# A change to a kernel

A Trainium2 kernel in Tile. Each change is traced through the code before it is run; then its result is given, and at the end why.

## The inputs

From the reference program:

~~~python
D_MODEL = 1024
BATCH = 1
SEQ = 256
DEPTH = 1
HEAD_DIM = 64
N_HEADS = 4
BRANCH_W = N_HEADS * HEAD_DIM
N_BRANCH = 4
Q_BLOCK = 128
CMP_BLOCK = 32
SEL_BLOCK = 64
SEL_TOPK = 16
NSA_WINDOW = 512
SWA_WINDOW = 128
SWA_KV_HEADS = 2
RET_CHUNK = 128
RMS_EPS = 1e-6
LN_EPS = 1e-5
NEG_INF = -1e30
TINY = 1e-30
FORCED_SCORE = 1e4
IN_WIDTHS = (
    BRANCH_W, 6 * HEAD_DIM, 3 * N_HEADS, BRANCH_W,
    BRANCH_W, SWA_KV_HEADS * HEAD_DIM, SWA_KV_HEADS * HEAD_DIM, BRANCH_W,
    BRANCH_W, BRANCH_W, BRANCH_W, BRANCH_W,
    BRANCH_W, BRANCH_W, BRANCH_W, BRANCH_W,
)
IN_W = sum(IN_WIDTHS)
IN_OFFSETS = tuple(int(v) for v in np.cumsum(IN_WIDTHS)[:-1])
DEPTH_2 = 2
N_A_LAYERS = DEPTH_2 // 2
N_B_LAYERS = DEPTH_2 - N_A_LAYERS
CONV_WIDTH = 31
DIFF_HEADS = 8
DIFF_HEAD_DIM = 64
DIFF_V_DIM = 2 * DIFF_HEAD_DIM
ROT_DIM = DIFF_HEAD_DIM // 4
ROPE_THETA = 500000.0
MEM_TOKENS = 256
MEM_HEADS = 4
MEM_HEAD_DIM = D_MODEL // MEM_HEADS
SUBLN_EPS = 1e-5
def setup_inputs(seed=0):
    out = dict(first_inputs(seed))
    for name, value in second_inputs(seed + 1).items():
        if name != "x":
            out[name + "_2"] = value
    return out
def setup_inputs(seed=0):
    import zlib
    import numpy as np
    out = dict(_drawn_inputs(seed))
    spreads = {}
    factors = {'b_ada': 3.063,
     'norm_g': 3.098,
     'cmp_pos': 8.0,
     'sink': 8.0,
     'norm_mix_2': 3.468,
     'norm_mem_2': 8.0,
     'norm_ffn_2': 3.117,
     'norm_final_2': 2.963,
     'conv_b_pw1_2': 5.93,
     'conv_ln_g_2': 2.907,
     'conv_ln_b_2': 5.5,
     'conv_b_pw2_2': 3.209,
     'kv_norm_2': 4.857,
     'diff_lambda_k1_2': 4.685,
     'diff_lambda_k2_2': 5.248,
     'diff_subln_g_2': 6.195}
    for name, (base, spread) in spreads.items():
        noise = np.random.default_rng([zlib.crc32(name.encode()), seed]).standard_normal(out[name].shape)
        drawn = base * np.exp(spread * noise) if base else spread * noise
        out[name] = jnp.asarray(drawn.astype(out[name].dtype))
    for name, factor in factors.items():
        out[name] = (out[name] * factor).astype(out[name].dtype)
    return out
~~~

## The kernel

This version passes the check below. Parts that the changes do not touch are left out, as marked.

~~~python
import math
from contextlib import ExitStack
import numpy as np
import concourse.bass as bass
import concourse.tile as tile
from concourse import mybir
F32 = mybir.dt.float32
F32R = mybir.dt.float32r
I32 = mybir.dt.int32
AF = mybir.ActivationFunctionType
ALU = mybir.AluOpType
AX = mybir.AxisListType
PSUM = bass.MemoryType.PSUM
P = 128
D = 1024
S = 256
HID = 2816
UW = 2048
TINY = 1e-30
NEG = -8e30
LAMBDA_INIT = 0.8 - 0.6 * math.exp(-0.3)
A_Q, A_KV, A_G, A_Z = 0, 256, 640, 652
B_Q, B_K, B_V, B_Z = 908, 1164, 1292, 1420
C_Q, C_K, C_V, C_Z = 1676, 1932, 2188, 2444
D_Q, D_K, D_V, D_Z = 2700, 2956, 3212, 3468
def _cols(*spans):
    return np.concatenate([np.arange(a, a + n) for a, n in spans])
def _win_blocks():
    return [
        ("aq", _cols((A_Q, 256)), 8),
        ("akv", _cols((A_KV + 128, 64), (A_KV + 256, 64), (A_KV, 128)), 8),
        ("dv", _cols((D_V, 256), (A_G, 12)), 4),
        ("v", _cols((A_KV + 192, 64), (A_KV + 320, 64), (B_V, 128), (C_V, 256)), 4),
        ("bq", _cols((B_Q, 64), (B_Q + 128, 64), (B_Q + 64, 64), (B_Q + 192, 64)), 8),
        ("bkck0", _cols((B_K, 128), (C_K, 128)), 8),
        ("ck1cq0", _cols((C_K + 128, 128), (C_Q, 128)), 8),
        ("cq1dk0", _cols((C_Q + 128, 128), (D_K, 128)), 8),
        ("dk1dq0", _cols((D_K + 128, 128), (D_Q, 128)), 8),
        ("dq1", _cols((D_Q + 128, 128)), 8),
        ("zab", _cols((A_Z, 256), (B_Z, 256)), 4),
        ("zcd", _cols((C_Z, 256), (D_Z, 256)), 4),
    ]
_START = "mmm" + "am" * 8 + "mm"
_GATE_AT = "dv"
N_EARLY = _START.count("m")
def _units():
    u = []
    def fm(key, mat, n, cols=None):
        for j in range(0, n, 256):
            u.append((f"{key}{j // 256}", mat, cols, 0, 8, j, min(256, n - j)))
    def tm(key, mat, n, cols=None, nw=512):
        for j in range(0, n, nw):
            for k in range(2):
                u.append((f"{key}{j // nw}k{k}", mat, cols, 4 * k, 4, j, min(nw, n - j)))
    mem = []
    for i in range(2):
        mem += [(f"mv{i}_{n}k{k}", f"mem_w_v{i}", None, 4 * k, 4, 512 * n, 512) for n in range(2) for k in range(2)]
        mem += [(f"mk{i}_{j}", f"mem_w_k{i}", None, 0, 8, 256 * j, 256) for j in range(4)]
    ada = [(f"ada{n}k{k}", "w_ada", None, 4 * k, 4, 512 * n, 512) for n in range(6) for k in range(2)]
    for kind in _START:
        u.append(mem.pop(0) if kind == "m" else ada.pop(0))
    for name, cols, kc in _win_blocks():
        if name == _GATE_AT:
            u += ada
        if kc == 8:
            fm(name, "w_in", len(cols), cols)
        else:
            tm(name, "w_in", len(cols), cols)
    todo = [(i, n) for i in range(4) for n in range(2)]
    br = [(f"br{i}_{n}", f"w_br{i}", None, 0, 2, 512 * n, 512) for i, n in todo]
    for k, (i, n) in enumerate(todo):
        u += [(f"mg{i}_{n}k{h}", f"w_merge{i}", None, 4 * h, 4, 512 * n, 512) for h in range(2)]
        if k > 1:
            u.append(br[k - 2])
    u += br[6:]
    tm("wo", "w_out", D)
    for j in range(4):
        u.append((f"pwa{j}", "w_pw1", None, 0, 8, 256 * j, 256))
        u.append((f"pwg{j}", "w_pw1", None, 0, 8, D + 256 * j, 256))
    u += mem
    tm("pwo", "w_pw2", D)
    def mem_ffn(i):
        tm(f"mq{i}_", f"mem_w_q{i}", D)
        tm(f"mo{i}_", f"mem_w_o{i}", D)
        for j in range(HID // 256):
            u.append((f"fg{i}_{j}", f"ffn_w_gate{i}", None, 0, 8, 256 * j, 256))
            u.append((f"fu{i}_{j}", f"ffn_w_up{i}", None, 0, 8, 256 * j, 256))
            u.append((f"fd{i}_{j}", f"ffn_w_down{i}", None, 2 * j, 2, 0, D))
    mem_ffn(0)
    tm("dk", "diff_w_k", D)
    tm("dqs", "diff_w_q", D)
    tm("dvs", "diff_w_v", D)
    tm("dos", "diff_w_o", D)
    mem_ffn(1)
    return u
UNITS = _units()
UIDX = {u[0]: i for i, u in enumerate(UNITS)}
_COLS = [("c", 8), ("b_ada", 24), ("norm_g", 8), ("b_pw1", 16), ("b_dw", 8), ("w_dw", 256),
# ... lines 99 to 101 left out
COFF, NCOL = {}, 0
# ... lines 103 to 105 left out
_ROWS = ["final_g", "norm_final", "b_pw2", "small"]
ROFF = {n: i for i, n in enumerate(_ROWS)}
_TABS = [("ident", 128), ("cau", 256), ("strict", 128), ("cmpb", 64), ("cmpm", 16), ("invf", 8), ("eye32", 32)]
TOFF, NTAB = {}, 0
# ... lines 110 to 112 left out
def _tables():
# ... lines 114 to 129 left out
    tab["eye32"] = 0.5 * np.tile(np.eye(32), (4, 1))
# ... lines 131 to 139 left out
def _fm(v):
    return np.asarray(v).reshape(-1, P).T
def _arrays(inp):
# ... lines 143 to 149 left out
    for i in range(2):
        for n in ("mem_w_q", "mem_w_k", "mem_w_v", "mem_w_o", "ffn_w_gate", "ffn_w_up", "ffn_w_down"):
            mats[f"{n}{i}"] = g[f"{n}_2"][i]
    w = np.zeros((len(UNITS), P, UW), np.float32)
    for i, (_, m, cols, k0, kc, n0, nw) in enumerate(UNITS):
        a = mats[m][k0 * P:(k0 + kc) * P]
# ... lines 156 to 178 left out
    memt = g["mem_2"][0].reshape(2, P, 8, P).transpose(3, 0, 2, 1).reshape(P, UW)
# ... lines 180 to 184 left out
def body(ctx, tc, a, out, dbg=None):
    nc = tc.nc
    dbg = dbg or {}
    V, A, T, SY = nc.vector, nc.scalar, nc.tensor, nc.sync
    cp = ctx.enter_context(tc.tile_pool(name="cp", bufs=1))
    ring = ctx.enter_context(tc.tile_pool(name="ring", bufs=1))
    acts = ctx.enter_context(tc.tile_pool(name="acts", bufs=1))
    sm = ctx.enter_context(tc.tile_pool(name="sm", bufs=3))
    pm = ctx.enter_context(tc.tile_pool(name="pm", bufs=4, space=PSUM))
    pa = ctx.enter_context(tc.tile_pool(name="pa", bufs=4, space=PSUM))
    dr = ctx.enter_context(tc.tile_pool(name="dr", bufs=1, space=bass.MemoryType.DRAM))
    uid = [0]
    def nm(s):
        uid[0] += 1
        return f"{s}_{uid[0]}"
    def tl(pool, tag, w, bufs=1, dt=F32):
        return pool.tile([P, w], dt, tag=tag, name=nm(tag), bufs=bufs)
    def smt(tag, w, bufs=3):
        return sm.tile([P, w], F32, tag=tag, name=nm(tag), bufs=bufs)
    def mmp():
        return pm.tile([P, 512], F32, tag="mm", name=nm("mm"))
    def atp():
        return pa.tile([P, 512], F32, tag="at", name=nm("at"))
    def dump(name, ap):
        if name in dbg:
            SY.dma_start(dbg[name], ap)
    tabs = cp.tile([P, NTAB], F32, name="tabs")
    cols = cp.tile([P, NCOL], F32, name="cols")
    srow = cp.tile([P, 320], F32, name="srow")
    x = cp.tile([P, 2, D], F32, name="x")
    def tab(n):
        return tabs[:, TOFF[n]:TOFF[n] + dict(_TABS)[n]]
    def col(n, i=0, w=1):
        return cols[:, COFF[n] + i:COFF[n] + i + w]
    ident = tab("ident")
    def bcrow(n):
        t = tl(sm, "bc", D, 2)
        SY.dma_start(t, a["rows"][ROFF[n]:ROFF[n] + 1, :].to_broadcast([P, D]))
        return t
    def raw_unit(key, parts=1):
        i = UIDX[key]
        kc, nw = UNITS[i][4], UNITS[i][6]
        t = tl(ring, "raw", UW, 3)
        step = kc * nw // parts
        for s in range(0, kc * nw, step):
            SY.dma_start(t[:, s:s + step], a["w"][i, :, s:s + step])
            if first:
                first.pop(0)()
        return t, kc, nw
    def split_into(hi, lo, src):
        A.copy(hi, src)
        V.tensor_tensor(lo, src, hi.bitcast(F32), ALU.subtract)
    first = []
    def unit(key, parts=1):
        t, kc, nw = raw_unit(key, parts)
        r = []
        step = D if kc == 8 or kc * nw == D else kc * nw // 2
        for s in range(0, kc * nw, step):
            hi, lo = tl(ring, "whi", D, 5, F32R), tl(ring, "wlo", D, 5, F32R)
            for s2 in range(0, step, 512):
                e2 = min(step, s2 + 512)
                split_into(hi[:, s2:e2], lo[:, s2:e2], t[:, s + s2:s + e2])
            r.append(tuple(z[:, :step].rearrange("p (k n) -> p k n", n=P if kc == 8 else nw) for z in (hi, lo)))
        return r
    def fmv(t):
        return t.rearrange("p (b k t) -> p b k t", b=2, k=8)
    def new_act():
        return fmv(tl(acts, "act", UW, 4, F32R)), fmv(tl(acts, "act", UW, 4, F32R))
    def to_fm(o, act, w):
        (xh, xl), (wh, wl) = act, w
        for k in range(8):
            for i, (w_, x_) in enumerate(((wh, xh), (wh, xl), (wl, xh))):
                T.matmul(o, w_[:, k, :], x_[:, :, k, :], start=k == 0 and i == 0, stop=k == 7 and i == 2)
    def to_tm(o, act, b, ws, nsl=slice(None)):
        xh, xl = act
        tot = sum(w[0].shape[1] for w in ws)
        k = 0
        for wh, wl in ws:
            for kk in range(wh.shape[1]):
                for i, (x_, w_) in enumerate(((xh, wh), (xl, wh), (xh, wl))):
                    T.matmul(o, x_[:, b, k, :], w_[:, kk, nsl], start=k == 0 and i == 0, stop=k == tot - 1 and i == 2)
                k += 1
    def tm_phase(key, act, fin, nb=2):
        for n in range(nb):
            ws = unit(f"{key}{n}k0") + unit(f"{key}{n}k1")
            nw = ws[0][0].shape[2]
            for b in range(2):
                p = mmp()
                to_tm(p[:, :nw], act, b, ws)
                fin(b, n, p)
    MAGIC = 0x5F3759DF - (1 << 22) - (1 << 31)
    def rsqrt(hv, n):
        y = smt(f"rsy{n}", n)
        t = smt(f"rst{n}", n)
        V.tensor_scalar(t.bitcast(I32), hv.bitcast(I32), 1, None, ALU.logical_shift_right)
        V.tensor_scalar(y.bitcast(I32), t.bitcast(I32), -1, MAGIC, ALU.mult, ALU.add)
        for i in range(3):
            if n == 1:
                V.scalar_tensor_tensor(t, y, hv, y, ALU.mult, ALU.mult)
            else:
                V.tensor_tensor(t, y, y, ALU.mult)
                V.tensor_tensor(t, t, hv, ALU.mult)
            y2 = smt(f"rsy{n}", n) if i < 2 else smt(f"rsr{n}", n, 6)
            V.scalar_tensor_tensor(y2, t, 1.5, y, ALU.subtract, ALU.mult)
            y = y2
        return y
    def transposes(srcs):
        p = atp()
        for c, s in enumerate(srcs):
            T.transpose(p[:, c * P:(c + 1) * P], s, ident)
        return p[:, :len(srcs) * P]
    def k_t(p):
        return p.rearrange("p (k t) -> p k t", t=P)
    def chunks(src, c0, n=4):
        return [src[:, (c0 + c) * P:(c0 + c + 1) * P] for c in range(n)]
    class Prep:
        def __init__(self, *gains):
            self.gains, self.acts, self.hv, self.r = gains, None, {}, [None, None]
        def part(self, b, n, stat=True):
            if self.acts is None:
                self.acts = [new_act() for _ in self.gains]
            xb = x[:, b, n * 512:n * 512 + 512]
            p = transposes(chunks(xb, 0))
            for (hi, lo), g in zip(self.acts, self.gains):
                for i in range(4):
                    c, sl = 4 * n + i, slice(i * P, i * P + P)
                    A.activation(hi[:, b, c, :], p[:, sl], AF.Copy, scale=g[:, c:c + 1])
                    V.scalar_tensor_tensor(lo[:, b, c, :], p[:, sl], g[:, c:c + 1], hi[:, b, c, :].bitcast(F32), ALU.mult, ALU.subtract)
            if stat:
                self.stat(b, n)
        def stat(self, b, n, eps=1e-6):
            ss, hv = smt("ss", 1), smt("hv", 1)
            A.activation(tl(sm, "junk", 512, 1), x[:, b, n * 512:n * 512 + 512], AF.Square, accum_out=ss)
            if n == 0:
                V.tensor_scalar(hv, ss, 0.5 / D, 0.5 * eps, ALU.mult, ALU.add)
                self.hv[b] = hv
            else:
                V.scalar_tensor_tensor(hv, ss, 0.5 / D, self.hv[b], ALU.mult, ALU.add)
                self.r[b] = rsqrt(hv, 1)
    def x_stat(b):
        q = Prep()
        q.stat(b, 0)
        q.stat(b, 1)
        return q.r[b]
    def over_partitions(r):
        t = tl(sm, "rbc", 256, 2)
        A.copy(t, transposes([z.to_broadcast([P, P]) for z in r]))
        return t
    def transposed(pool, pieces, bufs=3):
        r = []
        for s in range(0, len(pieces), 4):
            part = pieces[s:s + 4]
            p = transposes(part)
            t = tl(pool, "pt", 512, bufs)
            (A.copy if (s // 4) % 2 == 0 else V.tensor_copy)(t[:, :P * len(part)], p)
            r += chunks(t, 0, len(part))
        return r
    def fin_x(nxt, scale=0.5):
        def fin(b, n, p):
            nsl = slice(n * 512, n * 512 + 512)
            V.scalar_tensor_tensor(x[:, b, nsl], p, scale if isinstance(scale, float) else scale[b], x[:, b, nsl], ALU.mult, ALU.add)
            if nxt is not None:
                nxt.part(b, n)
        return fin
    X_AT = 8
    FMAX = -3.0e38
    kvd = [[dr.tile([P, UW], F32, name=f"kvd{i}{j}") for j in range(2)] for i in range(2)]
    rope = cp.tile([P, 2, 2, 8], F32, name="rope")
    lam = cp.tile([P, 1], F32, name="lam")
    subg = cp.tile([P, 1], F32, name="subg")
    gq = cp.tile([P, 8], F32, name="gq")
    early = ctx.enter_context(ExitStack())
    pz = early.enter_context(tc.tile_pool(name="pz", bufs=1))
    with tc.tile_pool(name="p0", bufs=1) as p0:
        memt = tl(p0, "memt", UW)
        mact = new_act()
        def mem_part(b, h):
            def load():
                o = b * D + 512 * h
                SY.dma_start(memt[:, o:o + 512], a["memt"][:, o:o + 512])
                sl = slice(4 * h, 4 * h + 4)
                split_into(mact[0][:, b, sl], mact[1][:, b, sl], fmv(memt)[:, b, sl])
            return load
        spills, late = [], []
        def mem_units():
            for i in range(2):
                vv = tl(p0, "kst", UW) if i else tl(pz, "mgd", UW)
                vvv = vv.rearrange("p (b n) -> p b n", b=2)
                for n in range(2):
                    ws = unit(f"mv{i}_{n}k0", 1 if i + n else 2)
                    yield
                    ws += unit(f"mv{i}_{n}k1", 1 if i + n else 2)
                    for b in range(2):
                        p = mmp()
                        to_tm(p, mact, b, ws)
                        A.copy(vvv[:, b, n * 512:n * 512 + 512], p)
                    if n == 1:
                        (spills.append if i == 0 else late.append)((kvd[i][1], vv))
                    yield
                for j in range(4):
                    u = unit(f"mk{i}_{j}")
                    if j % 2 == 0:
                        kT = tl(pz, "tm", D, 3)
                    p = mmp()
                    for jj in range(2):
                        to_fm(p[:, jj * 256:jj * 256 + 256], mact, u[jj])
                    o = j % 2 * 512
                    V.tensor_copy(kT[:, o:o + 512], p)
                    spills.append((kvd[i][0][:, 512 * j:512 * j + 512], kT[:, o:o + 512]))
                    yield
        mem_part(0, 0)()
        first += [mem_part(1, 0), mem_part(0, 1), mem_part(1, 1)]
        mem = mem_units()
        n0 = _START.index("a")
        for _ in range(n0):
            next(mem)
        SY.dma_start(cols, a["cols"])
        ct = smt("ct", 8)
        A.activation(ct, col("c", 0, 8), AF.Tanh, scale=0.5)
        V.scalar_tensor_tensor(ct, ct, 1.0, col("c", 0, 8), ALU.add, ALU.mult)
        csil = cp.tile([P, 8], F32, name="csil")
        V.tensor_copy(csil, ct)
        mod = cp.tile([P, 24], F32, name="mod")
        xT = tl(p0, "xT", UW)
        xTv = fmv(xT)
        pada = [None]
        def ada_unit(n, k2):
            t = raw_unit(f"ada{n}k{k2}")[0].rearrange("p (k n) -> p k n", k=4)
            if k2 == 0:
                pada[0] = atp()
# ... lines 415 to 417 left out
            if k2 == 1:
                rowt = tl(sm, "xs", 512, 3)
                A.copy(rowt, pada[0])
                p = transposes(chunks(rowt, 0))
                m4 = smt("m4", 4)
                V.tensor_reduce(m4, p.rearrange("p (c g i) -> p c g i", c=4, g=4)[:, :, :, 0], AX.X, ALU.add)
                V.scalar_tensor_tensor(mod[:, 4 * n:4 * n + 4], m4, 0.5, col("b_ada", 4 * n, 4), ALU.mult, ALU.add)
        def x_rows():
            for b in range(2):
                xs = tl(p0, "xn", D, 2)
                V.tensor_scalar(xs, x[:, b, :], x_stat(b), None, ALU.mult)
                for c0 in (0, 4):
                    A.copy(xTv[:, b, c0:c0 + 4, :], k_t(transposes(chunks(xs, c0))))
        def h_rows():
            gs = cp.tile([P, 8], F32, name="gs")
            V.scalar_tensor_tensor(gs, mod[:, 8:16], 1.0, col("norm_g", 0, 8), ALU.add, ALU.mult)
            for c in range(8):
                V.tensor_scalar(xTv[:, :, c, :], xTv[:, :, c, :], gs[:, c:c + 1], mod[:, c:c + 1], ALU.mult, ALU.add)
                if c % 2:
                    sl = slice(c - 1, c + 1)
                    for b in range(2):
                        split_into(hact[0][:, b, sl, :], hact[1][:, b, sl, :], xTv[:, b, sl, :])
        hact = new_act()
        ia = 0
        for i, kind in enumerate(_START[n0:]):
            if i == 1:
                SY.dma_start(tabs, a["tabs"])
            if i == X_AT:
                SY.dma_start(x.rearrange("p b n -> p (b n)"), a["x"])
                x_rows()
            if kind == "m":
                next(mem)
                continue
            ada_unit(ia // 2, ia % 2)
            ia += 1
            if ia == 8:
                h_rows()
        for o, i in late:
            SY.dma_start(o, i)
        dump("mod", mod)
        dump("h", xT)
        SY.dma_start(srow, a["rows"][ROFF["small"]:ROFF["small"] + 1, 0:320].to_broadcast([P, 320]))
        posi = cp.tile([P, 2], I32, name="posi")
        SY.dma_start(posi, a["posn"])
        posf = cp.tile([P, 2], F32, name="posf")
        V.tensor_copy(posf, posi)
        ang, turns = smt("ang", 16), smt("turns", 16)
        for b in range(2):
            V.tensor_scalar(ang[:, b * 8:b * 8 + 8], tab("invf"), posf[:, b:b + 1], None, ALU.mult)
        BIGC = float(1.5 * 2 ** 23)
        V.tensor_scalar(turns, ang, float(1.0 / (2 * math.pi)), BIGC, ALU.mult, ALU.add)
        V.tensor_scalar(turns, turns, BIGC, None, ALU.subtract)
        rest, left = 2 * math.pi, ang
        for bits in (7, 7, 7, None):
            if bits is None:
                c = float(np.float32(rest))
            else:
                q = 2.0 ** (math.floor(math.log2(rest)) - bits)
                c = math.floor(rest / q) * q
# ... lines 477 to 497 left out
    with tc.tile_pool(name="p1", bufs=1) as p1:
        nsat = tl(sm, "bc", D, 2)
        SY.dma_start(nsat, a["bias"][:, :D])
        nsab = nsat.rearrange("p (h k) -> p h k", h=4)
        f2 = lambda: tl(p1, "f2", 512, 5).rearrange("p (c t) -> p c t", c=2)
        qk = {}
        vt = p1.tile([P, 2, 512], F32, name="vt")
        dvt = p1.tile([P, 2, 268], F32, name="dvt")
        def fm_unit(key):
            p = mmp()
            for j, w in enumerate(unit(key + "0")):
                to_fm(p[:, j * 256:j * 256 + 256], hact, w)
            return p
        p = fm_unit("aq")
        qk["aq"] = f2()
        A.copy(qk["aq"].rearrange("p c t -> p (c t)"), p)
        p = fm_unit("akv")
        kw = qk["akw"] = f2()
        A.copy(kw[0:64, 0, :], p[0:64, 0:256])
        V.tensor_copy(kw[64:128, 1, :], p[64:128, 0:256])
        A.copy(kw[64:128, 0, :], p[0:64, 0:256])
        V.tensor_copy(kw[0:64, 1, :], p[64:128, 0:256])
        ac = tl(p1, "t2", 512, 5).rearrange("p (j c) -> p j c", c=16)
        V.memset(ac, 0.0)
        for hf in (slice(0, 64), slice(64, 128)):
            o = hf.start // 8
            V.tensor_tensor(ac[hf, :, o:o + 8].rearrange("p j c -> p c j"), p[hf, 256:512].rearrange("p (c j) -> p c j", c=8),
# ... lines 525 to 528 left out
        V.tensor_scalar(gq, mod[:, 16:24], 0.25, None, ALU.mult)
        tm_phase("dv", hact, lambda b, n, p: A.copy(dvt[:, b, :], p[:, :268]), 1)
        tm_phase("v", hact, lambda b, n, p: A.copy(vt[:, b, :], p), 1)
        p = atp()
        for i in range(4):
            w1 = tl(sm, "xs", 512, 3)
            SY.dma_start(w1, a["w1"][:, i * 512:i * 512 + 512])
            for j in range(8):
                T.matmul(p[:16, :64], ac[:, 8 * i + j, :], w1[:, j * 64:j * 64 + 64], start=i + j == 0, stop=i == 3 and j == 7)
        csa = tl(p1, "t2", 512, 5)
        csa, ct = csa[:, :64], csa[:, 64:128]
# ... lines 540 to 543 left out
        cs = p1.tile([P, 4, 32], F32, name="cs")
# ... lines 545 to 549 left out
        kc = p1.tile([P, 8], F32, name="kc")
# ... lines 551 to 553 left out
        vcbd = p1.tile([P, 256], F32, name="vcbd")
# ... lines 555 to 562 left out
        def fin_z(i):
            def fin(b, n, p):
                z = p1.tile([P, 512], F32, name=nm("z"))
                zt = tl(p1, "t2", 512, 5)
                A.activation(zt, p, AF.Tanh, scale=0.5)
                V.scalar_tensor_tensor(z, zt, 1.0, p, ALU.add, ALU.mult)
                sz[i][b], sz[i + 1][b] = z[:, :256], z[:, 256:]
            return fin
        tm_phase("zab", hact, fin_z(0), 1)
        tm_phase("zcd", hact, fin_z(2), 1)
        tg = p1.tile([P, 2, 12], F32, name="tg")
        A.activation(tg, dvt[:, :, 256:268], AF.Tanh, scale=0.5)
        yh, yl = (tl(acts, "act", UW, 4, F32R).rearrange("p (i b k t) -> p i b k t", i=4, b=2, k=2) for _ in range(2))
        def finish_branch(i, b, o, sc):
            y = tl(p1, "y", 256, 2)
            V.scalar_tensor_tensor(y, o, sc, sz[i][b], ALU.mult, ALU.mult)
            dump(f"y{i}{b}", y)
            split_into(yh[:, i, b], yl[:, i, b], k_t(transposes(chunks(y, 0, 2))))
        def t2():
            return tl(p1, "t2", 512, 5)
        def half(i):
            return slice(64 * i, 64 * i + 64)
        def nsa(b):
            nk = P * (b + 1)
            qs = slice(b * P, b * P + P)
            m, nmx, den = smt("m", 12), smt("nmx", 12), smt("den", 12)
            e = []
            pc = [atp(), atp()]
            for h in range(4):
                T.matmul(pc[h % 2][:, (h // 2) * 8:(h // 2) * 8 + 8], qk["aq"][half(h % 2), h // 2, qs], kc[half(h % 2), :])
            scv = smt("sc_", 32).rearrange("p (h j) -> p h j", h=4)
            cb = tab("cmpb").rearrange("p (b h j) -> p b h j", b=2, h=4)
            for hh in range(2):
                V.tensor_tensor(scv[:, hh::2, :], pc[hh][:, :16].rearrange("p (h j) -> p h j", h=2), cb[:, b, hh::2, :], ALU.add)
            mc = smt("mc", 4)
            V.tensor_reduce(mc, scv, AX.X, ALU.max)
            V.tensor_tensor(scv, scv, mc[:, :, None].to_broadcast([P, 4, 8]), ALU.subtract)
            ec = tl(p1, "ec", 128, 2)
            V.memset(ec, 0.0)
            ecv = ec.rearrange("p (h j) -> p h j", h=4)[:, :, 0:8]
            A.activation(ecv, scv, AF.Exp, scale=0.125)
            V.tensor_tensor(ecv, ecv, tab("cmpm").rearrange("p (b j) -> p b j", b=2)[:, b, None, :].to_broadcast([P, 4, 8]), ALU.mult)
            denv = den.rearrange("p (h r) -> p h r", h=4)
            V.tensor_reduce(denv[:, :, 0], ecv, AX.X, ALU.add)
            for h in range(4):
                p = atp()
                pv = p[:, :2 * nk].rearrange("p (r k) -> p r k", r=2)
                T.matmul(pv, qk["aq"][half(h % 2), h // 2, qs], kw[half(h % 2), :, :nk])
                sv = t2()[:, :2 * nk].rearrange("p (r k) -> p r k", r=2)
                for r in range(2):
                    V.tensor_tensor_reduce(out=sv[:, r], in0=pv[:, r], in1=nsab[:, h, 256 - nk:], scale=1.0, scalar=FMAX,
                                           op0=ALU.add, op1=ALU.max, accum_out=m[:, 3 * h + 1 + r:3 * h + 2 + r])
                V.tensor_scalar(nmx[:, 3 * h + 1:3 * h + 3], m[:, 3 * h + 1:3 * h + 3], -0.125, None, ALU.mult)
                for r in range(2):
                    i = 3 * h + 1 + r
                    A.activation(sv[:, r], sv[:, r], AF.Exp, bias=nmx[:, i:i + 1], scale=0.125, accum_out=den[:, i:i + 1])
                e.append(sv)
            rd, gsc = smt("rd", 12), smt("gsc", 12)
            V.tensor_scalar(rd, den, TINY, None, ALU.max)
            V.reciprocal(rd, rd)
            V.scalar_tensor_tensor(gsc, tg[:, b], 1.0, rd, ALU.add, ALU.mult)
            gv = gsc.rearrange("p (h r) -> p h r", h=4)
            V.tensor_tensor(ecv, ecv, gv[:, :, 0:1].to_broadcast([P, 4, 8]), ALU.mult)
            pct = tl(p1, "pct", P, 2)
            A.copy(pct, transposes([ec]))
            o = atp()
            T.matmul(o[:, :256], pct, vcbd, start=True, stop=False, skip_group_check=True)
            for h in range(4):
                for r in range(2):
                    i = 3 * h + 1 + r
                    V.tensor_scalar(e[h][:, r], e[h][:, r], gsc[:, i:i + 1], None, ALU.mult)
            todo = [(h, r, kb) for h in range(4) for r in range(2) for kb in range(b + 1)]
            pts = transposed(p1, [e[h][:, r, kb * P:(kb + 1) * P] for h, r, kb in todo])
            for n, ((h, r, kb), pt) in enumerate(zip(todo, pts)):
                T.matmul(o[:, half(h)], pt, vt[:, kb, half(r)], start=False, stop=n == len(todo) - 1, skip_group_check=True)
            finish_branch(0, b, o[:, :256], 0.5)
        def scores(qn, kn, b, half_of, chunk_of, kchunk_of):
            nk = P * (b + 1)
            ps, n, r = [atp(), atp()], [0, 0], []
            for h in range(4):
                hf = half_of(h)
                o = ps[hf][:, n[hf] * 256:n[hf] * 256 + nk]
                n[hf] += 1
                T.matmul(o, qk[qn][half(hf), chunk_of(h), b * P:b * P + P], qk[kn][half(hf), kchunk_of(h), :nk])
                r.append(o)
            return r
        def weigh(b, av, col_of):
            todo = [(h, kb) for h in range(4) for kb in range(b + 1)]
            pts = transposed(p1, [av[h][:, kb * P:(kb + 1) * P] for h, kb in todo])
            o = atp()
            for (h, kb), pt in zip(todo, pts):
                c = col_of(h)
                T.matmul(o[:, half(h)], pt, vt[:, kb, c:c + 64], start=kb == 0, stop=kb == b)
            return o[:, :256]
        def h_d(t):
            return t.rearrange("p (h d) -> p h d", d=64)
        def swa(b):
# ... lines 660 to 663 left out
            for h in range(4):
                s = t2()[:, :nk]
                V.tensor_tensor_reduce(out=s, in0=ps[h], in1=swab[:, h, 256 - nk:], scale=1.0, scalar=FMAX, op0=ALU.add,
                                       op1=ALU.max, accum_out=m[:, h:h + 1])
                e.append(s)
            V.scalar_tensor_tensor(m[:, 4:8], m[:, 0:4], 0.125, srow[:, 0:4], ALU.mult, ALU.max)
            V.tensor_scalar(nmx[:, 0:4], m[:, 4:8], -1.0, None, ALU.mult)
# ... lines 671 to 681 left out
        def stick(b):
# ... lines 683 to 685 left out
            for h in range(4):
# ... lines 687 to 697 left out
                V.scalar_tensor_tensor(t[:, 256:256 + nk], t[:, :nk], 1.0, sf[:, 1:nk + 1], ALU.add, ALU.mult)
                av.append(t[:, 256:256 + nk])
            finish_branch(2, b, weigh(b, av, lambda h: 256 + 64 * h), 0.5)
        def retention():
            dect = tl(sm, "bc", D, 2)
            SY.dma_start(dect, a["dec"])
            decv = dect.rearrange("p (h q) -> p h q", h=4)
            sd = {}
# ... lines 706 to 720 left out
                    for kb in range(b + 1):
                        q0 = (b - kb) * P
                        T.matmul(o[:, half(h)], sd[h, kb][:, q0:q0 + P], dvt[:, kb, half(h)], start=kb == 0, stop=kb == b)
                pv = h_d(o[:, :256])
                mu = smt("mu", 4)
                V.tensor_reduce(mu, pv, AX.X, ALU.add)
                V.tensor_scalar(mu, mu, 1.0 / 64, None, ALU.mult)
                xc = tl(p1, "ov", 256, 2)
                xv = h_d(xc)
                V.tensor_tensor(xv, pv, mu[:, :, None].to_broadcast([P, 4, 64]), ALU.subtract)
                sq = t2()[:, :256]
                A.activation(sq, xc, AF.Square)
                hv = smt("hv4", 4)
                V.tensor_reduce(hv, h_d(sq), AX.X, ALU.add)
                V.tensor_scalar(hv, hv, 0.5 / 64, 0.5e-5, ALU.mult, ALU.add)
                rs = rsqrt(hv, 4)
                V.tensor_tensor(xv, xv, rs[:, :, None].to_broadcast([P, 4, 64]), ALU.mult)
                finish_branch(3, b, xc, 1.0)
        for o, i in spills:
            SY.dma_start(o, i)
        nsa(1)
        nsa(0)
        swat = tl(sm, "bc", D, 2)
        SY.dma_start(swat, a["bias"][:, D:])
        swab = swat.rearrange("p (h k) -> p h k", h=4)
        def fm_pair(key, n0, c0, n1=None, c1=None):
            p = fm_unit(key)
            for n, c, j, cpy in ((n0, c0, 0, A.copy), (n1, c1, 1, V.tensor_copy)):
                if n:
                    if n not in qk:
                        qk[n] = f2()
                    cpy(qk[n][:, c, :], p[:, 256 * j:256 * j + 256])
        fm_pair("bq", "bq", 0, "bq", 1)
        fm_pair("bkck0", "bk", 0, "ck", 0)
        swa(1)
        swa(0)
        fm_pair("ck1cq0", "ck", 1, "cq", 0)
# ... lines 758 to 762 left out
        retention()
        mgd = tl(pz, "mgd", UW).rearrange("p (b n) -> p b n", b=2)
        tms = {}
        def merge_gate(i, n):
            ws = unit(f"mg{i}_{n}k0") + unit(f"mg{i}_{n}k1")
            tv = tms[i, n] = tl(pz, "tm", D, 3).rearrange("p (b n) -> p b n", b=2)
            for b in range(2):
                p = mmp()
                to_tm(p, hact, b, ws)
                A.activation(tv[:, b], p, AF.Tanh, scale=0.5)
        def project(i, n):
            w = unit(f"br{i}_{n}")
            nsl = slice(n * 512, n * 512 + 512)
            tv = tms.pop((i, n))
            for b in range(2):
                p = mmp()
                to_tm(p, (yh[:, i], yl[:, i]), b, w)
                if i == 0:
                    V.scalar_tensor_tensor(mgd[:, b, nsl], tv[:, b], 1.0, p, ALU.add, ALU.mult)
                else:
                    t = t2()
                    V.scalar_tensor_tensor(t, tv[:, b], 1.0, p, ALU.add, ALU.mult)
                    V.tensor_tensor(mgd[:, b, nsl], mgd[:, b, nsl], t, ALU.add)
        todo = [(i, n) for i in range(4) for n in range(2)]
        for k, (i, n) in enumerate(todo):
# ... lines 788 to 791 left out
        def merged(n):
            if gact[0] is None:
                gact[0] = new_act()
            for b in range(2):
                p = k_t(transposes(chunks(mgd[:, b, :], 4 * n)))
                split_into(gact[0][0][:, b, 4 * n:4 * n + 4, :], gact[0][1][:, b, 4 * n:4 * n + 4, :], p)
        project(*todo[6])
        merged(0)
        project(*todo[7])
        merged(1)
        dump("mgd", mgd)
        gateb = tl(pz, "tm", D, 3)
        for c0 in (0, 4):
            A.copy(gateb[:, c0 * P:(c0 + 4) * P], transposes([gq[:, c0 + c:c0 + c + 1].to_broadcast([P, P]) for c in range(4)]))
        def fin_out(b, n, p):
            nsl = slice(n * 512, n * 512 + 512)
            t = t2()
            V.tensor_tensor(t, p, gateb[:, nsl], ALU.mult)
            V.tensor_tensor(x[:, b, nsl], x[:, b, nsl], t, ALU.add)
            nxt.part(b, n)
        fgm = cp.tile([P, 8], F32, name="fgm")
# ... lines 813 to 818 left out
    rr = []
    for b in range(2):
        r1 = nxt.r[b]
        V.scalar_tensor_tensor(x[:, b, :], x[:, b, :], r1, fg, ALU.mult, ALU.mult)
        dump("x1", x)
        r = smt("r12", 1)
        V.tensor_tensor(r, r1, x_stat(b), ALU.mult)
        rr.append(r)
    rbc = over_partitions(rr)
    for b in range(2):
        V.tensor_tensor(x[:, b, :], x[:, b, :], bp, ALU.add)
    with tc.tile_pool(name="p2", bufs=1) as p2:
        bgh = p2.tile([P, 8], F32, name="bgh")
        V.tensor_scalar(bgh, col("b_pw1", 8, 8), 0.5, None, ALU.mult)
        us = [p2.tile([P, 2, 288], F32, name=f"u{i}") for i in range(2)]
        for u in us:
            V.memset(u[:, :, 0:30], 0.0)
            V.memset(u[:, :, 286:288], 0.0)
        memt = tl(p2, "memt", UW)
        SY.dma_start(memt, a["memt"])
        cacc = p2.tile([P, 8, 256], F32, name="cacc")
        eye32 = tab("eye32")[:, None, :].to_broadcast([P, 32, 32])
        for j in range(4):
            ua, ug = unit(f"pwa{j}"), unit(f"pwg{j}")
            for jj in range(2):
                c = 2 * j + jj
                p = mmp()
                to_fm(p[:, 0:256], hact, ua[jj])
                to_fm(p[:, 256:512], hact, ug[jj])
                t = tl(p2, "glu", 512, 2)
                V.tensor_tensor(t.rearrange("p (i t) -> p i t", i=2), p.rearrange("p (i t) -> p i t", i=2),
                                rbc[:, None, :].to_broadcast([P, 2, 256]), ALU.mult)
                A.activation(t[:, :256], t[:, :256], AF.Identity, bias=col("b_pw1", c))
                A.activation(t[:, 256:], t[:, 256:], AF.Tanh, bias=bgh[:, c:c + 1], scale=0.5)
                u = us[j % 2]
                V.scalar_tensor_tensor(u[:, jj, 30:286], t[:, 256:], 1.0, t[:, :256], ALU.add, ALU.mult)
            rep = p2.tile([P, 2, 4, 284], F32, tag="rep", name=nm("rep"), bufs=2)
            cuts = ((0, 2),) if j < 3 else ((0, 1), (1, 2))
            for c0, c1 in cuts:
                for s in range(4):
                    for g in range(4):
                        o, i = rep[32 * s:32 * s + 32, c0:c1, g], u[32 * g:32 * g + 32, c0:c1, s:s + 284]
                        if (s + g) % 4 == 3:
                            A.copy(o, i)
                        else:
                            V.tensor_copy(o, i)
            p = atp()
            for jj in range(2):
                c = 2 * j + jj
                wd = p2.tile([P, 8, 4, 32], F32, tag="wd", name=nm("wd"), bufs=2)
                V.tensor_tensor(wd.rearrange("p t g j -> p (t g) j"), eye32,
                                col("w_dw", 32 * c, 32)[:, :, None].to_broadcast([P, 32, 32]), ALU.mult)
                for t_ in range(8):
                    for g in range(4):
                        T.matmul(p[32 * g:32 * g + 32, 256 * jj:256 * jj + 256], wd[:, t_, g, :],
                                 rep[:, jj, g, 4 * t_:4 * t_ + 256], start=t_ == 0, stop=t_ == 7, skip_group_check=True,
                                 tile_position=(0, 32 * g))
                A.activation(cacc[:, c, :], p[:, 256 * jj:256 * jj + 256], AF.Identity, bias=col("b_dw", c))
        dump("cacc", cacc)
        lbh, lgh = smt("lbh", 8), smt("lgh", 8)
        V.tensor_scalar(lgh, col("ln_g", 0, 8), 0.5, None, ALU.mult)
        V.tensor_scalar(lbh, col("ln_b", 0, 8), 0.5, None, ALU.mult)
        sact = new_act()
        for b in range(2):
            pt = [transposes([cacc[:, c, b * P:b * P + P] for c in range(c0, c0 + 4)]) for c0 in (0, 4)]
            st, mv, hv, nb = smt("st", 12), smt("mv", 2), smt("hv", 1), smt("nb", 1)
            for i in range(2):
                V.bn_stats(st[:, 6 * i:6 * i + 6], pt[i])
            V.bn_aggr(mv, st)
            V.tensor_scalar(hv, mv[:, 1:2], 0.5, 0.5e-5, ALU.mult, ALU.add)
            rs = rsqrt(hv, 1)
            V.scalar_tensor_tensor(nb, mv[:, 0:1], -1.0, rs, ALU.mult, ALU.mult)
            v = tl(p2, "lnv", D, 2)
            for i in range(2):
                A.activation(v[:, i * 512:i * 512 + 512], pt[i], AF.Identity, bias=nb, scale=rs)
            for c0 in (0, 4):
                p = transposes(chunks(v, c0))
                t, z = tl(p2, "lnt", 512, 2), tl(p2, "lnz", 512, 2)
                for i in range(4):
                    c, sl = c0 + i, slice(i * P, i * P + P)
                    A.activation(t[:, sl], p[:, sl], AF.Tanh, bias=lbh[:, c:c + 1], scale=lgh[:, c:c + 1])
                    V.tensor_scalar(z[:, sl], p[:, sl], col("ln_g", c), col("ln_b", c), ALU.mult, ALU.add)
                V.scalar_tensor_tensor(z, t, 1.0, z, ALU.add, ALU.mult)
                split_into(sact[0][:, b, c0:c0 + 4, :], sact[1][:, b, c0:c0 + 4, :], k_t(z))
        for j in range(N_EARLY - 12, 4):
            w = raw_unit(f"mk1_{j}")[0].rearrange("p (j k n) -> p j k n", j=2, k=8)
            p = mmp()
            for jj in range(2):
                for k in range(8):
                    T.matmul(p[:, jj * 256:jj * 256 + 256], w[:, jj, k, :], fmv(memt)[:, :, k, :], start=k == 0, stop=k == 7)
            kT = tl(p2, "glu", 512, 2)
            V.tensor_copy(kT, p)
            SY.dma_start(kvd[1][0][:, 512 * j:512 * j + 512], kT)
        nxt = Prep(col("norm_mem0", 0, 8))
        tm_phase("pwo", sact, fin_x(nxt))
    dump("x2", x)
    def mem_attention(i, prep):
        with tc.tile_pool(name=f"pm{i}", bufs=1) as pp:
            kTt, vvt = tl(pp, "kT", UW), tl(pp, "vv", UW)
            SY.dma_start(kTt, kvd[i][0])
            SY.dma_start(vvt, kvd[i][1])
            kT = kTt.rearrange("p (c m) -> p c m", c=8)
            vv = vvt.rearrange("p (b n) -> p b n", b=2)
            hact, r = prep.acts[0], prep.r
            oact = []
            def heads(b, n, pq):
                if not oact:
                    oact.append(new_act())
                qt, qT, e = tl(pp, "qt", 512, 3), tl(pp, "qT", 512, 3), tl(pp, "e", 512, 3)
                A.activation(qt, pq, AF.Copy, scale=r[b])
                V.tensor_copy(qT, transposes(chunks(qt, 0)))
                nx, den, rd = smt("nx", 2), smt("den2", 2), smt("rd2", 2)
                p = atp()
                for h in range(2):
                    for c in range(2):
                        cc = 2 * h + c
                        T.matmul(p[:, h * 256:h * 256 + 256], qT[:, cc * P:cc * P + P], kT[:, 4 * n + cc, :], start=c == 0, stop=c == 1)
                V.tensor_reduce(nx, p.rearrange("p (h m) -> p h m", h=2), AX.X, ALU.max, negate=True)
                V.tensor_scalar(nx, nx, 0.0625, None, ALU.mult)
                for h in range(2):
                    hs = slice(h * 256, h * 256 + 256)
                    A.activation(e[:, hs], p[:, hs], AF.Exp, bias=nx[:, h:h + 1], scale=0.0625, accum_out=den[:, h:h + 1])
                V.reciprocal(rd, den)
                for h in range(2):
                    hs = slice(h * 256, h * 256 + 256)
                    V.tensor_scalar(e[:, hs], e[:, hs], rd[:, h:h + 1], None, ALU.mult)
                pts = transposed(pp, chunks(e, 0))
                p = atp()
                for c in range(4):
                    cc = 4 * n + c
                    for kb in range(2):
                        T.matmul(p[:, c * P:c * P + P], vv[:, kb, cc * P:cc * P + P], pts[2 * (c // 2) + kb], start=kb == 0, stop=kb == 1)
                split_into(oact[0][0][:, b, 4 * n:4 * n + 4, :], oact[0][1][:, b, 4 * n:4 * n + 4, :], k_t(p))
            tm_phase(f"mq{i}_", hact, heads)
            nxt = Prep(col(f"norm_ffn{i}", 0, 8))
            tm_phase(f"mo{i}_", oact[0], fin_x(nxt, 1.0))
        return nxt
    def ffn(i, prep, nxt):
        with tc.tile_pool(name=f"pf{i}", bufs=1) as pp:
# ... lines 958 to 960 left out
            for b in range(2):
                rh.append(smt("rh", 1))
                V.tensor_scalar(rh[b], r[b], 0.5, None, ALU.mult)
            acc = [[mmp(), mmp()] for _ in range(2)]
            nj = HID // 256
            def down(j, ud, hh, hl, blocks=(0, 1)):
                for b in blocks:
                    bs = slice(b * P, b * P + P)
                    for jj in range(2):
                        wh, wl = ud[jj]
                        for n in range(2):
                            nsl = slice(n * 512, n * 512 + 512)
                            for q, (h_, w_) in enumerate(((hh, wh), (hl, wh), (hh, wl))):
                                T.matmul(acc[b][n], h_[:, jj, bs], w_[:, 0, nsl], start=j + jj + q == 0,
                                         stop=j == nj - 1 and jj == 1 and q == 2)
            prev = None
            for j in range(nj):
                ug, uu = unit(f"fg{i}_{j}"), unit(f"fu{i}_{j}")
                hh, hl = (tl(pp, n, 512, 2, F32R).rearrange("p (c t) -> p c t", c=2) for n in ("hidh", "hidl"))
                for jj in range(2):
                    p = atp()
                    to_fm(p[:, 0:256], hact, ug[jj])
                    to_fm(p[:, 256:512], hact, uu[jj])
                    t, f = tl(pp, "ft", 256, 2), tl(pp, "ff", 256, 2)
                    V.tensor_tensor(f, p[:, 0:256], rbc, ALU.mult)
                    A.activation(t, f, AF.Tanh, scale=0.5)
                    V.scalar_tensor_tensor(f, t, 1.0, f, ALU.add, ALU.mult)
                    V.tensor_tensor(f, f, p[:, 256:512], ALU.mult)
                    split_into(hh[:, jj, :], hl[:, jj, :], f)
                if prev is not None and j < nj - 1:
                    down(*prev)
                    prev = None
                pend = ([prev] if prev else []) + [(j, unit(f"fd{i}_{j}"), hh, hl)]
                prev = pend[-1]
            for b in range(2):
# ... lines 996 to 999 left out
    def rotate(pool, t, b):
        tv = t.rearrange("p (g d) -> p g d", g=8)
        a1, a2 = tv[:, :, 0:8], tv[:, :, 8:16]
        cs_ = rope[:, 0, b, None, :].to_broadcast([P, 8, 8])
        sn_ = rope[:, 1, b, None, :].to_broadcast([P, 8, 8])
        w = [tl(pool, f"ro{k}", 64, 2).rearrange("p (g d) -> p g d", g=8) for k in range(4)]
        V.tensor_tensor(w[0], a1, cs_, ALU.mult)
        V.tensor_tensor(w[1], a2, sn_, ALU.mult)
        V.tensor_tensor(w[2], a1, sn_, ALU.mult)
        V.tensor_tensor(w[3], a2, cs_, ALU.mult)
        V.tensor_tensor(a1, w[0], w[1], ALU.subtract)
        V.tensor_tensor(a2, w[2], w[3], ALU.add)
    def diff_attention(prep, nxt):
        with tc.tile_pool(name="pd", bufs=1) as pp:
# ... lines 1014 to 1017 left out
            def side(dst, key, act, then):
                def fin(b, n, p):
                    t = tl(pp, "qt", 512, 4)
                    A.activation(t, p, AF.Copy, scale=r[b])
                    rotate(pp, t, b)
                    A.copy(dst[:, 4 * n:4 * n + 4, b * P:b * P + P], k_t(transposes(chunks(t, 0))))
                    if then is not None:
                        for h2 in (2 * n, 2 * n + 1):
                            pend[b, h2] = then(b, h2)
                tm_phase(key, act, fin)
# ... lines 1028 to 1090 left out
            def fin_v(b, n, p):
                A.activation(vs[:, b, n * 512:n * 512 + 512], p, AF.Copy, scale=r[b])
                outputs(b, n)
# ... lines 1094 to 1115 left out
def build(arrays, dbg=None):
    import concourse.bacc as bacc
    nc = bacc.Bacc("TRN2", target_bir_lowering=False, num_devices=1)
    a = {k: nc.dram_tensor(f"in_{k}", v.shape, mybir.dt.from_np(v.dtype), kind="ExternalInput").ap() for k, v in arrays.items()}
    out = nc.dram_tensor("out_0_dram", (1, S, D), F32, kind="ExternalOutput").ap()
    d = None
    if dbg:
        d = {k: nc.dram_tensor("dbg_" + k, s, F32, kind="ExternalOutput").ap() for k, s in dbg.items() if k != "stop"}
        d["stop"] = dbg.get("stop")
    with tile.TileContext(nc) as tc, ExitStack() as ctx:
        body(ctx, tc, a, out, d)
    return nc
def kernel(**inputs):
    from concourse.bass_utils import run_bass_kernel_spmd
    arrays = _arrays(inputs)
    nc = build(arrays)
    r = run_bass_kernel_spmd(nc, [{f"in_{k}": v for k, v in arrays.items()}], core_ids=[0])
    return r.results[0]["out_0_dram"]
~~~

## The check

Each version is built for the chip and then run in the instruction-level simulator with its race detector on. The run must end, and the outputs must be finite and agree with the reference within bounds. A version can fail by a data race, a semaphore race, a deadlock, NaN or inf, wrong values, a read of memory that it has not written, or a refusal by the build. The simulator fills memory that was never written with NaN and refuses most reads of bytes that still belong to an earlier tile. Tile gives a tile its slot at its first write; tiles of one tag take their slots in the order in which the code first writes them, while other ready work may be reordered; a deadlock over slots is found when the kernel is built.

## Change 1, to the kernel above

~~~diff
--- before.py
+++ after.py
@@ -40,9 +40,8 @@
         ("zab", _cols((A_Z, 256), (B_Z, 256)), 4),
         ("zcd", _cols((C_Z, 256), (D_Z, 256)), 4),
     ]
-_START = "mmm" + "am" * 8 + "mm"
+_START = "mmm" + "am" * 8 + "m"
 _GATE_AT = "dv"
-N_EARLY = _START.count("m")
 def _units():
     u = []
     def fm(key, mat, n, cols=None):
@@ -52,10 +51,11 @@
         for j in range(0, n, nw):
             for k in range(2):
                 u.append((f"{key}{j // nw}k{k}", mat, cols, 4 * k, 4, j, min(nw, n - j)))
-    mem = []
+    mv, mk = ([], []), ([], [])
     for i in range(2):
-        mem += [(f"mv{i}_{n}k{k}", f"mem_w_v{i}", None, 4 * k, 4, 512 * n, 512) for n in range(2) for k in range(2)]
-        mem += [(f"mk{i}_{j}", f"mem_w_k{i}", None, 0, 8, 256 * j, 256) for j in range(4)]
+        mv[i].extend((f"mv{i}_{n}k{k}", f"mem_w_v{i}", None, 4 * k, 4, 512 * n, 512) for n in range(2) for k in range(2))
+        mk[i].extend((f"mk{i}_{j}", f"mem_w_k{i}", None, 0, 8, 256 * j, 256) for j in range(4))
+    mem = mv[0] + mk[0] + mk[1] + mv[1]
     ada = [(f"ada{n}k{k}", "w_ada", None, 4 * k, 4, 512 * n, 512) for n in range(6) for k in range(2)]
     for kind in _START:
         u.append(mem.pop(0) if kind == "m" else ada.pop(0))
@@ -365,33 +365,35 @@
                 sl = slice(4 * h, 4 * h + 4)
                 split_into(mact[0][:, b, sl], mact[1][:, b, sl], fmv(memt)[:, b, sl])
             return load
-        spills, late = [], []
+        soon, late = [], []
         def mem_units():
-            for i in range(2):
-                vv = tl(p0, "kst", UW) if i else tl(pz, "mgd", UW)
-                vvv = vv.rearrange("p (b n) -> p b n", b=2)
-                for n in range(2):
-                    ws = unit(f"mv{i}_{n}k0", 1 if i + n else 2)
+            vv = tl(pz, "mgd", UW)
+            vvv = vv.rearrange("p (b n) -> p b n", b=2)
+            for n in range(2):
+                ws = unit(f"mv0_{n}k0", 1 if n else 2)
+                yield
+                ws += unit(f"mv0_{n}k1", 1 if n else 2)
+                for b in range(2):
+                    p = mmp()
+                    to_tm(p, mact, b, ws)
+                    A.copy(vvv[:, b, n * 512:n * 512 + 512], p)
+                yield
+            late.append((kvd[0][1], vv))
+            for q in range(4):
+                kT = tl(pz, "tm", D, 3) if q else tl(p0, "kst", D)
+                for jj in range(2):
+                    u = unit(f"mk{q // 2}_{2 * (q % 2) + jj}")
+                    p = mmp()
+                    for j in range(2):
+                        to_fm(p[:, j * 256:j * 256 + 256], mact, u[j])
+                    V.tensor_copy(kT[:, 512 * jj:512 * jj + 512], p)
+                    if q > 1 and jj == 0:
+                        for o, i in soon:
+                            SY.dma_start(o, i)
+                        soon.clear()
                     yield
-                    ws += unit(f"mv{i}_{n}k1", 1 if i + n else 2)
-                    for b in range(2):
-                        p = mmp()
-                        to_tm(p, mact, b, ws)
-                        A.copy(vvv[:, b, n * 512:n * 512 + 512], p)
-                    if n == 1:
-                        (spills.append if i == 0 else late.append)((kvd[i][1], vv))
-                    yield
-                for j in range(4):
-                    u = unit(f"mk{i}_{j}")
-                    if j % 2 == 0:
-                        kT = tl(pz, "tm", D, 3)
-                    p = mmp()
-                    for jj in range(2):
-                        to_fm(p[:, jj * 256:jj * 256 + 256], mact, u[jj])
-                    o = j % 2 * 512
-                    V.tensor_copy(kT[:, o:o + 512], p)
-                    spills.append((kvd[i][0][:, 512 * j:512 * j + 512], kT[:, o:o + 512]))
-                    yield
+                o = D * (q % 2)
+                (late if q else soon).append((kvd[q // 2][0][:, o:o + D], kT))
         mem_part(0, 0)()
         first += [mem_part(1, 0), mem_part(0, 1), mem_part(1, 1)]
         mem = mem_units()
@@ -452,8 +454,6 @@
             ia += 1
             if ia == 8:
                 h_rows()
-        for o, i in late:
-            SY.dma_start(o, i)
         dump("mod", mod)
         dump("h", xT)
         SY.dma_start(srow, a["rows"][ROFF["small"]:ROFF["small"] + 1, 0:320].to_broadcast([P, 320]))
@@ -736,7 +736,7 @@
                 rs = rsqrt(hv, 4)
                 V.tensor_tensor(xv, xv, rs[:, :, None].to_broadcast([P, 4, 64]), ALU.mult)
                 finish_branch(3, b, xc, 1.0)
-        for o, i in spills:
+        for o, i in late:
             SY.dma_start(o, i)
         nsa(1)
         nsa(0)
@@ -834,8 +834,6 @@
         for u in us:
             V.memset(u[:, :, 0:30], 0.0)
             V.memset(u[:, :, 286:288], 0.0)
-        memt = tl(p2, "memt", UW)
-        SY.dma_start(memt, a["memt"])
         cacc = p2.tile([P, 8, 256], F32, name="cacc")
         eye32 = tab("eye32")[:, None, :].to_broadcast([P, 32, 32])
         for j in range(4):
@@ -875,6 +873,13 @@
                                  tile_position=(0, 32 * g))
                 A.activation(cacc[:, c, :], p[:, 256 * jj:256 * jj + 256], AF.Identity, bias=col("b_dw", c))
         dump("cacc", cacc)
+        mact = new_act()
+        for b in range(2):
+            for h in range(2):
+                m = tl(p2, "glu", 512, 2)
+                SY.dma_start(m, a["memt"][:, D * b + 512 * h:D * b + 512 * h + 512])
+                sl = slice(4 * h, 4 * h + 4)
+                split_into(mact[0][:, b, sl], mact[1][:, b, sl], k_t(m))
         lbh, lgh = smt("lbh", 8), smt("lgh", 8)
         V.tensor_scalar(lgh, col("ln_g", 0, 8), 0.5, None, ALU.mult)
         V.tensor_scalar(lbh, col("ln_b", 0, 8), 0.5, None, ALU.mult)
@@ -900,15 +905,14 @@
                     V.tensor_scalar(z[:, sl], p[:, sl], col("ln_g", c), col("ln_b", c), ALU.mult, ALU.add)
                 V.scalar_tensor_tensor(z, t, 1.0, z, ALU.add, ALU.mult)
                 split_into(sact[0][:, b, c0:c0 + 4, :], sact[1][:, b, c0:c0 + 4, :], k_t(z))
-        for j in range(N_EARLY - 12, 4):
-            w = raw_unit(f"mk1_{j}")[0].rearrange("p (j k n) -> p j k n", j=2, k=8)
-            p = mmp()
-            for jj in range(2):
-                for k in range(8):
-                    T.matmul(p[:, jj * 256:jj * 256 + 256], w[:, jj, k, :], fmv(memt)[:, :, k, :], start=k == 0, stop=k == 7)
-            kT = tl(p2, "glu", 512, 2)
-            V.tensor_copy(kT, p)
-            SY.dma_start(kvd[1][0][:, 512 * j:512 * j + 512], kT)
+        for n in range(2):
+            ws = unit(f"mv1_{n}k0") + unit(f"mv1_{n}k1")
+            for b in range(2):
+                p = mmp()
+                to_tm(p, mact, b, ws)
+                v = tl(p2, "glu", 512, 2)
+                A.copy(v, p)
+                SY.dma_start(kvd[1][1][:, D * b + 512 * n:D * b + 512 * n + 512], v)
         nxt = Prep(col("norm_mem0", 0, 8))
         tm_phase("pwo", sact, fin_x(nxt))
     dump("x2", x)
~~~

### Trace

1. The diff, hunk by hunk.
 - `_START` loses one "m" and `N_EARLY` is removed.
 - `_units` orders the memory units mv0, mk0, mk1, mv1.
 - `mem_units` is rewritten: tags "mgd" and "tm" in `pz`, "kst" in `p0` (now width D), lists `soon` and `late`.
 - The old `late` loop at the end of the early phase goes. The loop before `nsa(1)` now walks `late`.
 - In `p2` the "memt" tile and its load go. A new `mact` (two "act" slots) is filled through "glu" tiles.
 - The raw mk1 loop in `p2` becomes an mv1 loop through "whi"/"wlo", "mm" banks and "glu", writing `kvd[1][1]`.

2. Unit names and order. `_START` is now "mmm" + "am"*8 + "m", so it holds 3 + 8 + 1 = 12 "m" and 8 "a". `mem` has 4 + 4 + 4 + 4 = 16 entries, so 12 are popped early and the four mv1 units reach `u += mem`. `UIDX` is built from names. Every name requested by the changed lines exists: mv0_{0,1}k{0,1}, mk0_0..3, mk1_0..3, mv1_{0,1}k{0,1}. `mk{q // 2}_{2 * (q % 2) + jj}` gives mk0_0, 0_1, 0_2, 0_3, then mk1_0..3. The last printed use of `N_EARLY` was the removed raw loop. Names close.

3. Memory loads by the `first` list. `mem_part(0, 0)()` runs directly, and three callables remain. `unit("mv0_0k0", 2)` makes two DMAs and pops two; `unit("mv0_0k1", 2)` pops the third, before the first `to_tm`. All four pieces of `mact` are therefore written before they are read, and the `parts` values match the old ones for i = 0.

4. Generator stepping by hand. Yields: n=0 gives yields 1 and 2; n=1 gives 3 and 4. Then q=0 gives 5, 6; q=1 gives 7, 8; q=2 gives 9, 10; q=3 gives 11, 12. Code between yields runs on the following `next`.
 - Call 5: `late.append((kvd[0][1], vv))`, then q=0, jj=0.
 - Call 7: after the q=0 inner loop, `soon` gets (`kvd[0][0][:, 0:1024]`, kst tile). Then q=1, jj=0.
 - Call 9: `late` gets (`kvd[0][0][:, 1024:2048]`, kT of q=1). Then q=2, jj=0 issues the `soon` DMA and clears it.
 - Call 11: `late` gets (`kvd[1][0][:, 0:1024]`, kT of q=2). Then q=3, jj=0; `soon` is empty.
 - Call 12: q=3, jj=1, copies the second half, stops at yield 12.

5. Question: who executes the append for q=3? The line `(late if q else soon).append((kvd[q // 2][0][:, o:o + D], kT))` stands outside the `jj` loop, after its `yield`. A thirteenth `next` would be needed. Calls made: `for _ in range(n0): next(mem)` with `n0 = _START.index("a")` = 3, and one per "m" in `_START[3:]`, which holds 8 + 1 = 9. Total 12. The printed code has no further `next(mem)` and no loop to exhaustion. Before the change the append stood before the `yield`, so stopping there lost nothing.

6. Could an omitted line make the thirteenth call? Lines 477 to 497 are left out and unchanged. In the version that passed, 13 calls stopped after mk1_0, and the later loop ran from `N_EARLY - 12` = 1, recomputing mk1_1 to mk1_3. That accounts exactly for 13 calls, leaving no sign of an extra one. The verdict rests on the printed calls.

7. Consequence. `late` holds three entries when `for o, i in late: SY.dma_start(o, i)` runs before `nsa(1)`. `kvd[1][0][:, 1024:2048]` has no writer: the removed `p2` loop was the other writer of that half, and the new one writes only `kvd[1][1]`. In `mem_attention(1)`, `SY.dma_start(kTt, kvd[i][0])` takes all 2048 columns. Columns 1024 on are `kT[:, 4:8, :]`, used at n=1 by `T.matmul(..., kT[:, 4 * n + cc, :], ...)`. That half of the DRAM tile was never written, so it carries the NaN fill.

8. Question: does a slot deadlock come earlier? "tm" has three slots: q=1, 2, 3. Merge gates reuse them after the `late` reads of q=1 and q=2, and q=3 has no reader to wait for. "mgd" is reused after its own spill, which is issued before `merge_gate` and `project`. The "kst" tile is spilled at call 9, inside `p0`. No cycle appears there.

9. "act" slots in `p2`. With four slots, `hact` holds two and `mact` two. `sact` can follow `hact`, whose last reads are the `to_fm` calls of j=3, earlier in code. `nxt` first writes in `fin_x` during "pwo", after the mv1 matmuls have read `mact`. The order closes.

10. Layout of the new `p2` load. `memt` is transposed to (p, b, k, t), so columns `D * b + 512 * h` start k = 4h of block b; `k_t(m)` is [128, 4, 128], equal to `mact[0][:, b, sl]`. The mv1 output of block b, columns 512n, lands at `D * b + 512 * n`, the layout `vvt` expects. "whi" needs 2 + 2 tiles for `ws`, within 5. Each "glu" tile is written whole before its reader.

11. Engine legality. `A.copy(v, p)` reads fp32 PSUM into SBUF; the Trainium skill's PSUM page allows ScalarE reads and bars DMA from PSUM, and here the DMA reads the SBUF copy. Space falls: "kst" shrinks and "memt" leaves `p2`.

12. Weighing. The lost q=3 spill is certain on every schedule; no race, deadlock or build refusal was found ahead of it. The remaining doubt is naming: an unwritten read can be reported as such, but the stated treatment of never-written memory is the NaN fill, which would surface as non-finite values in the second memory attention. The forecast is a failure by NaN, with a reported unwritten read as the second possibility.

Verdict before the run: it produces NaN or inf (chance of passing: 4 in 100).

### Result

The version produced NaN or inf.

~~~text
NonfiniteError: kvd10_81 has 131072 nan elements, 50%
~~~

## Trying a fix

Steps 5 and 7 found this fault. `kvd10` is `kvd[1][0]`; its 131072 NaN elements are 128 partitions times columns 1024 to 2047, the 50% of the missing q=3 spill. The repair must register that spill before the last `yield` reached.

~~~diff
--- before.py
+++ after.py
@@ -382,4 +382,6 @@
             for q in range(4):
                 kT = tl(pz, "tm", D, 3) if q else tl(p0, "kst", D)
+                c0 = D * (q % 2)
+                (late if q else soon).append((kvd[q // 2][0][:, c0:c0 + D], kT))
                 for jj in range(2):
                     u = unit(f"mk{q // 2}_{2 * (q % 2) + jj}")
@@ -393,6 +395,4 @@
                         soon.clear()
                     yield
-                o = D * (q % 2)
-                (late if q else soon).append((kvd[q // 2][0][:, o:o + D], kT))
         mem_part(0, 0)()
         first += [mem_part(1, 0), mem_part(0, 1), mem_part(1, 1)]
~~~

Call 11 now registers q=3 and call 12 fills its second half, so `late` holds four entries before `nsa(1)` and both halves of `kvd[1][0]` are written. The `soon` entry still leaves at call 9, after both its copies. Slots and space totals stay the same; the third "tm" slot gains a reader issued ahead of its merge-gate reuse. A fault in values hidden behind the NaN is the main remaining risk, and looks small. Chance of passing: 93 in 100.

The patched version passed the check.

The pass confirms that the patch cures the fault: call 11 records q = 3, and the copies of calls 11 and 12 are traced before `for o, i in late:`. It adds no order beyond that spill and gives up nothing of the change. It was not run on a chip. "The repair must register that spill before the last `yield` reached" is too strong: a thirteenth `next(mem, None)` before the `late` loop would also reach the old append.

## Why change 1 failed

The deciding rule, that a generator runs only to its next `yield`, is Python's; the calls and yields it is applied to are in the printed code. Before the change each append stood ahead of its `yield`, and the `p2` loop wrote what the early calls left. A chip would be harmed too (not run): no printed line writes that half, so the keys would be whatever DRAM holds.

The trace in hindsight. Step 5 decided it, with step 4's stepping and step 7's missing writer; these hold on recounting. The word recomputing in step 6 is a slip: in the old version the `p2` loop was the first to compute `mk1_1` to `mk1_3`. Step 6 reached past the left-out lines 477 to 497 by matching the old version's 13 calls against `N_EARLY - 12` = 1, and the message agrees that no thirteenth call came. The result also settles step 12's doubt over naming: the report is NaN, on the DRAM tile itself. The pass of the patched version settles, in the simulator, the slot, layout and legality questions of steps 8 to 11.

To carry over. When work in a generator is moved after a `yield`, count the `next` calls against the yields and check that the last block after a yield is still reached, above all when the change also removes another writer of the same bytes.
